# A change to a kernel

A Trainium2 kernel in raw Bass. Each change is traced through the code before it is run; then its result is given, and at the end why.

## The inputs

From the reference program:

~~~python
D_MODEL = 1024
BATCH = 1
SEQ = 256
DEPTH = 1
N_META = 16
EPS = 1e-6
BLOCK = 128
D_RNN = D_MODEL
RG_BLOCKS = 8
RG_BS = D_RNN // RG_BLOCKS
CONV_W = 4
RG_C = 8.0
MLA_HEADS = 16
Q_LORA = 384
KV_LORA = 256
QK_NOPE = 64
QK_ROPE = 32
V_DIM = 64
ROPE_BASE = 10000.0
PEER_HEADS = 8
PEER_NKEYS = 128
PEER_EXPERTS = PEER_NKEYS * PEER_NKEYS
PEER_QDIM = 256
PEER_TOPK = 16
IN_SIZES = (D_RNN, D_RNN, Q_LORA, KV_LORA, QK_ROPE, D_MODEL, D_MODEL)
IN_SPLITS = tuple(int(s) for s in np.cumsum(IN_SIZES)[:-1])
D_IN = int(sum(IN_SIZES))
DEPTH_2 = 2
N_A_LAYERS = DEPTH_2 // 2
N_B_LAYERS = DEPTH_2 - N_A_LAYERS
D_FF = ((8 * D_MODEL // 3) + 127) // 128 * 128
CONV_WIDTH = 31
HEAD_DIM = 128
N_HEADS = D_MODEL // HEAD_DIM
MOBA_BLOCK = 256
MOBA_TOPK = 3
Q_CHUNK = 32
RMS_EPS = 1e-6
LN_EPS = 1e-5
MACARON_WEIGHT = 0.5
NEG_INF = -1e30
_drawn_inputs = setup_inputs
def setup_inputs(seed=0):
    out = dict(first_inputs(seed))
    for name, value in second_inputs(seed + 1).items():
        if name != "x":
            out[name + "_2"] = value
    return out
def setup_inputs(seed=0):
    import zlib
    import numpy as np
    out = dict(_drawn_inputs(seed))
    spreads = {}
    factors = {'norm1_g': 3.36,
     'rg_ba': 8.0,
     'rg_bx': 6.246,
     'q_norm_g': 6.457,
     'kv_norm_g': 6.664,
     'final_g': 4.05,
     'ffn_norm_post_2': 3.606,
     'mix_norm_pre_2': 3.025,
     'mix_norm_post_2': 2.845,
     'conv_ln_b_2': 2.671,
     'kv_norm_2': 4.657,
     'norm2_g': 5.156,
     'conv_b_in_2': 4.89,
     'conv_b_dw_2': 3.556}
    for name, (base, spread) in spreads.items():
        noise = np.random.default_rng([zlib.crc32(name.encode()), seed]).standard_normal(out[name].shape)
        drawn = base * np.exp(spread * noise) if base else spread * noise
        out[name] = __import__('jax').numpy.asarray(drawn.astype(out[name].dtype))
    for name, factor in factors.items():
        out[name] = (out[name] * factor).astype(out[name].dtype)
    return out
~~~

## The kernel

This version passes the check below. Parts that the changes do not touch are left out, as marked.

~~~python
from contextlib import ExitStack
import numpy as np
import concourse.bass as bass
from concourse import mybir
ACT = mybir.ActivationFunctionType
ALU = mybir.AluOpType
AX = mybir.AxisListType
BF16 = mybir.dt.bfloat16
F32 = mybir.dt.float32
F32R = mybir.dt.float32r
I32 = mybir.dt.int32
U32 = mybir.dt.uint32
D = 1024
NC = D // 128
NMETA = 16
NX = 256
T = NMETA + NX
NFF = 22
HEADS1 = 16
NOPE, ROPE, VD = 64, 32, 64
HEADS2 = 8
PH, PK, NKEY = 8, 16, 128
CW, DWW = 4, 31
SLAB = 8
NRAW, NSPLIT = 3, 4
NPE = 3
LAG = 1
BIG = 1e30
PARAMS = (
# ... lines 30 to 35 left out
PCOL = {}
# ... lines 37 to 40 left out
NPAR = _n
def n_tiles():
    block1 = 8 * (2 + 1 + 3 + 8 + 8 + 8 + 8) + 16 + 3 * 16 + 2 * 8 + 2 * 8 + 3 * 64
    peer = 8 * 16 + 2 * 128 * 8
    block2 = 4 * (8 * 44 + 22 * 8) + 8 * 16 + 64 + 8 * 16 + 64 + 64
    return block1 + peer + block2
NSLAB = -(-n_tiles() // SLAB)
class Queue:
    def __init__(self, engine, sem):
        self.e, self.sem, self.n, self.seen = engine, sem, 0, {}
    def __call__(self, ins):
        ins.then_inc(self.sem, 1)
        self.n += 1
        return (self.sem, self.n)
    def last(self):
        return (self.sem, self.n)
    def wait(self, *tokens):
        for sem, value in tokens:
            if value > self.seen.get(id(sem), 0):
                self.seen[id(sem)] = value
                self.e.wait_ge(sem, value)
class Program:
    def __init__(self, nc, stream):
        self.nc, self.stream = nc, stream
        self.ctx = ExitStack()
        sem = lambda name: self.ctx.enter_context(nc.semaphore(name))
        self.sem = sem
        self.V = Queue(nc.vector, sem("s_dve"))
        self.A = Queue(nc.scalar, sem("s_act"))
        self.P = Queue(nc.tensor, sem("s_pe"))
        self.G = Queue(nc.gpsimd, sem("s_pool"))
        self.S = Queue(nc.sync, sem("s_sp"))
        self.order = []
        self.PS = self.ctx.enter_context(nc.psum_tensor("PS", [128, 8, 512], F32))
        self.free = [[] for _ in range(8)]
        self.cnt = 0
    def sb(self, name, shape, dt=F32, ctx=None, side="left"):
        return (ctx or self.ctx).enter_context(self.nc.sbuf_tensor(name, shape, dt, side=side))
    def load(self, dst, src, queue=None):
        sem = self.sem(f"s_ld{self.cnt}")
        self.cnt += 1
        (queue or self.S).e.dma_start(dst, src).then_inc(sem, 16)
        return (sem, 16)
    def fence(self):
        ends = [q.last() for q in (self.V, self.A, self.P, self.G)]
        for q in (self.V, self.A, self.G):
            q.wait(*ends)
    def bank(self, b):
        self.P.wait(*self.free[b])
        self.free[b] = []
        return self.PS[:, b, :]
    def ring_init(self):
        nc = self.nc
        self.raw = [self.sb(f"raw{i}", [128, SLAB * 128]) for i in range(NRAW)]
        self.whi = [self.sb(f"whi{i}", [128, SLAB * 128], F32R) for i in range(NSPLIT)]
        self.wlo = [self.sb(f"wlo{i}", [128, SLAB * 128], F32R) for i in range(NSPLIT)]
        self.s_raw = [self.sem(f"s_raw{i}") for i in range(NRAW)]
        self.hi_tok, self.lo_tok, self.used = {}, {}, {}
        self.pos, self.ready, self.lo_next = 0, 0, 0
    def fetch(self, s):
        if s >= NSLAB:
            return
        if s >= NRAW:
            self.S.wait(self.lo_tok[s - NRAW])
        self.S.e.dma_start(self.raw[s % NRAW][:, :], self.stream[s]).then_inc(self.s_raw[s % NRAW], 16)
    def landed(self, s):
        return (self.s_raw[s % NRAW], 16 * (s // NRAW + 1))
    def split_hi(self, s):
        self.A.wait(self.landed(s), *([self.used[s - NSPLIT]] if s >= NSPLIT else []))
        self.hi_tok[s] = self.A(self.nc.scalar.activation(self.whi[s % NSPLIT][:, :], self.raw[s % NRAW][:, :], ACT.Copy))
    def split_lo(self, s):
        hi, lo = self.whi[s % NSPLIT], self.wlo[s % NSPLIT]
        self.V.wait(self.landed(s), self.hi_tok[s], *([self.used[s - NSPLIT]] if s >= NSPLIT else []))
        self.lo_tok[s] = self.V(self.nc.vector.tensor_tensor(lo[:, :], self.raw[s % NRAW][:, :], hi[:, :].bitcast(F32),
                                                             ALU.subtract))
        self.fetch(s + NRAW)
# ... lines 117 to 130 left out
    def tile(self, name, k, c, n=1):
        self.refill()
        s, j = divmod(self.pos, SLAB)
        assert j + n <= SLAB
        for i in range(n):
            self.order.append((name, k, c + i))
        self.P.wait(self.lo_tok[s])
        self.pos += n
        cols = slice(j * 128, (j + n) * 128)
        return self.whi[s % NSPLIT][:, cols], self.wlo[s % NSPLIT][:, cols]
    def tile_end(self, ins):
        if self.pos % SLAB == 0:
            t = self.P(ins)
            self.used[self.pos // SLAB - 1] = t
            return t
        return None
    def mm(self, out, l, r, start, stop):
        return self.nc.tensor.matmul(out, l, r, start=start, stop=stop, skip_group_check=True)
    def mm3(self, out, l, r, start=True, stop=True):
        self.mm(out, l[0], r[0], start, False)
        self.mm(out, l[0], r[1], False, False)
        return self.mm(out, l[1], r[0], False, stop)
    def wmm(self, out, name, k, c, x, start, stop, want=False):
        w = self.tile(name, k, c)
        ins = self.mm3(out, w, x, start, stop)
        t = self.tile_end(ins)
        if want and t is None:
            t = self.P(ins)
        return t
    def act(self, out, in_, func, after=(), **kw):
        self.A.wait(*after)
        return self.A(self.nc.scalar.activation(out, in_, func, **kw))
    def tt(self, out, a, b, op, after=()):
        self.V.wait(*after)
        return self.V(self.nc.vector.tensor_tensor(out, a, b, op))
    def ts(self, out, a, s1, s2, op0, op1=None, after=()):
        self.V.wait(*after)
        if op1 is None:
            return self.V(self.nc.vector.tensor_scalar(out, a, s1, s2, op0))
        return self.V(self.nc.vector.tensor_scalar(out, a, s1, s2, op0, op1))
    def stt(self, out, a, s, b, op0, op1, after=()):
        self.V.wait(*after)
        return self.V(self.nc.vector.scalar_tensor_tensor(out, a, s, b, op0, op1))
    def lo(self, lo, src, hi, after=()):
        return self.tt(lo, src, hi.bitcast(F32), ALU.subtract, after)
    def colsum(self, b, blocks, n):
        return ColSum(self, b, blocks, n)
    def spread(self, b, col, blocks, after):
        t = None
        for i, (c0, n) in enumerate(blocks):
            t = self.ts(self.diag[i][0:n, 0:n], self.ident[0:n, 0:n], col[0:n, i:i + 1], None, ALU.mult,
                        after=after)
        ps = self.bank(b)
        self.P.wait(t)
        for i, (c0, n) in enumerate(blocks):
            ins = self.mm(ps[:, c0:c0 + n], self.ones[0:n, :], self.diag[i][0:n, 0:n], i == 0, True)
        return self.P(ins)
    def rstd(self, cs, dim, eps, b):
        self.rstd_col(cs, dim, eps)
        return self.spread(b, self.rcol, cs.blocks, [self.rcol_tok])
    def rstd_col(self, cs, dim, eps):
        t = cs.done()
        for c, n, i0 in cs.spans():
            ta = self.act(self.std[0:n, i0:i0 + c], cs.ps[0:n, i0:i0 + c], ACT.Sqrt, after=[t], scale=1.0 / dim,
                          bias=eps[0:n, :])
        self.free[cs.b] = [ta]
        for c, n, i0 in cs.spans():
            self.V.wait(ta)
            self.rcol_tok = self.V(self.nc.vector.reciprocal(self.rcol[0:n, i0:i0 + c], self.std[0:n, i0:i0 + c]))
    def scale_split(self, xs, gs, rb, tmps, his, los, after=()):
        toks, late = [], None
        for x, g, tmp, hi, lo in zip(xs, gs, tmps, his, los):
            t = self.stt(tmp, x, g, rb, ALU.mult, ALU.mult, after=after)
            th = self.act(hi, tmp, ACT.Copy, after=[t, *after])
            if late:
                toks.append(self.lo(*late))
            late = (lo, tmp, hi, [th])
        toks.append(self.lo(*late))
        return toks
class ColSum:
    def __init__(self, pr, b, blocks, n):
        self.pr, self.b, self.blocks, self.n, self.i = pr, b, blocks, n, 0
        self.ps = pr.bank(b)
    def add(self, x, after):
        pr = self.pr
        pr.P.wait(*after)
        for j, (c0, n) in enumerate(self.blocks):
            self.ins = pr.mm(self.ps[0:n, j:j + 1], x[:, c0:c0 + n], pr.ones[:, 0:1],
                             self.i == 0 and j == 0, self.i == self.n - 1)
        self.i += 1
    def done(self):
        assert self.i == self.n
        return self.pr.P(self.ins)
    def spans(self):
        out = []
        for j, (c0, n) in enumerate(self.blocks):
            if out and out[-1][1] == n:
                out[-1] = (out[-1][0] + 1, n, out[-1][2])
            else:
                out.append((1, n, j))
        return out
XB = [(0, 128), (128, 128)]
TB = [(0, 128), (128, 128), (256, 16)]
def build(nc, stream, params, consts, xt, mt, keys, out, stop=None):
    pr = Program(nc, stream)
    V, A, P, G, S = pr.V, pr.A, pr.P, pr.G, pr.S
    sb, act, tt, ts, stt, lo = pr.sb, pr.act, pr.tt, pr.ts, pr.stt, pr.lo
    vec = nc.vector
    H = sb("H", [128, NC, T])
# ... lines 240 to 242 left out
    pr.ones, pr.ident = ones[:, :], con[:, :]
    pr.diag = [sb(f"diag{i}", [128, 128])[:, :] for i in range(3)]
    pr.std = sb("std", [128, 4])[:, :]
    pr.rcol = sb("rcol", [128, 4])[:, :]
    eps6 = sb("eps6", [128, 1])[:, :]
    eps5 = sb("eps5", [128, 1])[:, :]
    half = sb("half", [128, 4 * NC])
    pr.ring_init()
    X = [H[:, c, NMETA:T] for c in range(NC)]
# ... lines 252 to 263 left out
    def finish():
        V.wait(*[q.last() for q in (V, A, P, G)])
        t = V(vec.memset(pr.std[:, 0:1], 0.0))
        S.wait(t)
        t = pr.load(out, H[:, :, NMETA:T])
        S.wait(t)
        return pr.order
# ... lines 271 to 279 left out
def block1(pr, env):
    nc, V, A, P, G, S = pr.nc, pr.V, pr.A, pr.P, pr.G, pr.S
    act, tt, ts, stt, lo = pr.act, pr.tt, pr.ts, pr.stt, pr.lo
    H, X, col, consts, eps6 = env["H"], env["X"], env["col"], env["consts"], env["eps6"]
    vec = nc.vector
    ctx = ExitStack()
    sb = lambda name, shape, dt=F32: pr.sb(name, shape, dt, ctx)
    nh, nl = sb("nh", [128, NC, T], F32R), sb("nl", [128, NC, T], F32R)
    R = sb("R", [128, NC, T])
    XR = sb("XR", [128, NC, CW - 1 + T])
    XC = sb("XC", [128, NC, T])
# ... lines 291 to 299 left out
    oh, ol = sb("oh", [128, NC, NX], F32R), sb("ol", [128, NC, NX], F32R)
# ... lines 301 to 330 left out
    pr.free[7] = [ntok[-1]]
# ... lines 332 to 361 left out
        t1 = act(ckv[:, m, :], banks[m][:, 0:T], ACT.Copy, after=[done[m]])
        t2 = act(R[:, m, :], banks[m][:, 0:T], ACT.Square, after=[done[m], ntok[-1]])
        pr.free[m] = [t2]
# ... lines 365 to 368 left out
    pr.free[2] = [t]
# ... lines 370 to 381 left out
    pr.free[7] = [kvtok[-1]]
    qsum = pr.colsum(6, XB, 3)
    for m in range(3):
        t1 = act(cq[:, m, :], banks[3 + m][:, 0:NX], ACT.Copy, after=[done[3 + m]])
        t2 = act(R[:, 2 + m, 0:NX], banks[3 + m][:, 0:NX], ACT.Square, after=[done[3 + m]])
# ... lines 387 to 392 left out
    pr.free[7] = [qtok[-1]]
# ... lines 394 to 402 left out
        ps = pr.bank(br)[:, 0:T]
        tr = pr.wmm(ps, "rg_wa", m, 0, xc, True, True, want=True)
        t = act(R[:, m, :], ps, ACT.Sigmoid, after=[tr, qtok[-1], kvtok[-1]], bias=col("ba", m))
        pr.free[br] = [t]
        gtok["r", m] = t
        ps = pr.bank(bi)[:, 0:T]
        ti = pr.wmm(ps, "rg_wx", m, 0, xc, True, True, want=True)
        gtok["pe", m] = ti
        wait = [ti] + ([gtok["ix", m - 2]] if m >= 2 else [])
        ti = act(isig[:, m % 2, :], ps, ACT.Sigmoid, after=wait, bias=col("bx", m))
        pr.free[bi] = [ti]
        gtok["ix", m] = tt(XC[:, m, :], XC[:, m, :], isig[:, m % 2, :], ALU.mult, after=[ti])
        gtok["t", m] = act(XR[:, m, 0:T], R[:, m, :], ACT.Tanh, after=[t, gtok["c", m]], scale=ls[:, 9, m:m + 1])
    for m in range(NC):
        ps = pr.bank(m % 2)[:, 0:T]
# ... lines 418 to 424 left out
        gtok["c", m] = t
        wait = [t] + ([gtok["pe", m - 2]] if m >= 2 else [])
        th = act(xch[:, m % 2, :], XC[:, m, :], ACT.Copy, after=wait)
        gtok["x", m] = lo(xcl[:, m % 2, :], XC[:, m, :], xch[:, m % 2, :], [th, *wait])
# ... lines 429 to 433 left out
    ps = {ig: pr.bank(n) for n, ig in enumerate(vb)}
    for k in range(2):
        for g in range(2):
            w = pr.tile("ukv_v", k, 4 * g, 4)
# ... lines 438 to 445 left out
        pr.free[b] = [t_v]
# ... lines 447 to 449 left out
        for _ in range(n):
# ... lines 451 to 463 left out
    def project_k(h):
        ps = pr.bank(3)[:, 0:T]
        for k in range(2):
            t = pr.wmm(ps, "ukv_k", k, h // 2, kvn[k], k == 0, k == 1, want=k == 1)
        for j in range(2):
            s = (h + j) % 4
            wait = [t, t_kr] + ([s_done[h + j - 4]] if h + j >= 4 else [])
            th = act(Kh[0:64, s, :], ps[64 * j:64 * j + 64, :], ACT.Copy, after=wait)
            ktok[h + j] = lo(Kl[0:64, s, :], ps[64 * j:64 * j + 64, :], Kh[0:64, s, :], [th, *wait])
        pr.free[3] = [ktok[h + 1]]
    def project_q(h):
        ps = pr.bank(2)[:, 0:NX]
        for k in range(3):
            if h == 0:
                P.wait(qtok[k])
            t = pr.wmm(ps, "uq", k, h, qn[k], k == 0, k == 2, want=k == 2)
        wait = [s_done[h - 2]] if h >= 2 else []
        t = tt(qs[:, h % 2, :], ps, qtab[:, :], ALU.mult, after=[t, t_qt, *([qtk[h - 2]] if h >= 2 else [])])
        pr.free[2] = [t]
        th = act(qh[:, h % 2, :], qs[:, h % 2, :], ACT.Copy, after=[t, *wait])
        qtk[h] = lo(ql[:, h % 2, :], qs[:, h % 2, :], qh[:, h % 2, :], [th, *wait])
    seg = [NX, T]
    ptok = {"PT": [], "o": None}
    def scores(h):
        P.wait(qtk[h], ktok[h])
        for i in range(2):
            n = seg[i]
            ps = pr.bank(4 + i)[:, 0:n]
            c = slice(128 * i, 128 * i + 128)
            ins = pr.mm3(ps, (qh[:, h % 2, c], ql[:, h % 2, c]), (Kh[:, h % 4, 0:n], Kl[:, h % 4, 0:n]))
            s_done[h, i] = P(ins)
        s_done[h] = s_done[h, 1]
# ... lines 496 to 520 left out
        wait = [t] + ([ptok["O", h - 1]] if h else [])
# ... lines 522 to 524 left out
        pr.free[6] = [c]
        d = lo(PTl[0:16, 512:640], b7[0:16, 256:384], PTh[0:16, 512:640], [b])
        ptok["PT", h] = d
        pr.free[7] = [d]
    def outputs(h):
        ps = pr.bank(7)
# ... lines 531 to 535 left out
        ins = pr.mm3(ps[:, 128:256], (Vh[0:16, 2, c], Vl[0:16, 2, c]), (PTh[0:16, 512:640], PTl[0:16, 512:640]),
                     False, True)
# ... lines 538 to 542 left out
        pr.free[7] = [ptok["o"]]
    def rnn(h):
        if h < NC:
            m = h
            ta = act(R[:, m, :], R[:, m, :], ACT.Exp, after=[gtok["t", m]], scale=ls[:, 8, m:m + 1])
            t = tt(isig[:, m % 2, :], R[:, m, :], R[:, m, :], ALU.mult, after=[ta, gtok["ix", NC - 1]])
            gtok["s"] = stt(XR[:, m, 0:T], isig[:, m % 2, :], 1.0, XR[:, m, 0:T], ALU.add, ALU.mult, after=[t])
        if h == NC - 1:
# ... lines 551 to 558 left out
    for h in range(HEADS1):
# ... lines 560 to 569 left out
        outputs(h)
    ends = [fill["tok"]]
    t_ga = act(gate[2][:, :, :], gate[2][:, :, :], ACT.Sigmoid, after=ends)
    t_gr = act(gate[1][:, :, :], gate[1][:, :, :], ACT.Sigmoid, after=ends)
    t_ge = act(gate[0][:, :, :], gate[0][:, :, :], ACT.Gelu_apprx_tanh, after=ends)
    last_n1 = P.last()
    P.wait(ptok["o"])
    for m in range(NC):
        b = m % 6
        ps = pr.bank(b)[:, 0:NX]
        for k in range(NC):
            t = pr.wmm(ps, "w_attn_out", k, m, (oh[:, k, :], ol[:, k, :]), k == 0, k == NC - 1, want=k == NC - 1)
        t = tt(gate[2][:, m, :], ps, gate[2][:, m, :], ALU.mult, after=[t, t_ga])
        pr.free[b] = [t]
        t = tt(gate[0][:, m, :], gate[0][:, m, :], XR[:, m, NMETA:T], ALU.mult, after=[t_ge, gtok["h"]])
        th = act(nh[:, m, 0:NX], gate[0][:, m, :], ACT.Copy, after=[t, last_n1])
        t_hr = lo(nl[:, m, 0:NX], gate[0][:, m, :], nh[:, m, 0:NX], [th])
    att_read = P.last()
    P.wait(t_hr)
    mtok = []
    for m in range(NC):
        b = (m + 2) % 6
        ps = pr.bank(b)[:, 0:NX]
        for k in range(NC):
            t = pr.wmm(ps, "w_rnn_out", k, m, (nh[:, k, 0:NX], nl[:, k, 0:NX]), k == 0, k == NC - 1, want=k == NC - 1)
        t = tt(gate[1][:, m, :], ps, gate[1][:, m, :], ALU.mult, after=[t, t_gr])
        pr.free[b] = [t]
        t = tt(gate[1][:, m, :], gate[1][:, m, :], gate[2][:, m, :], ALU.add, after=[t])
        th = act(oh[:, m, :], gate[1][:, m, :], ACT.Copy, after=[t, att_read])
        mtok.append(lo(ol[:, m, :], gate[1][:, m, :], oh[:, m, :], [th]))
    xt = []
    for m in range(NC):
        b = (m + 4) % 6
        ps = pr.bank(b)[:, 0:NX]
        for k in range(NC):
            P.wait(mtok[k])
            t = pr.wmm(ps, "w_out", k, m, (oh[:, k, :], ol[:, k, :]), k == 0, k == NC - 1, want=k == NC - 1)
        xt.append(tt(X[m], X[m], ps, ALU.add, after=[t]))
        pr.free[b] = [xt[-1]]
    pr.xtok = xt
    ctx.close()
    pr.fence()
def norm_x(pr, X, xtok, sq, gs, eps, dst, b_sum=6, b_r=7, after=()):
    cs = pr.colsum(b_sum, XB, NC)
    for c in range(NC):
        t = pr.act(sq[:, c, :], X[c], ACT.Square, after=[xtok[c], *after])
        cs.add(sq[:, c, :], [t])
    rt = pr.rstd(cs, D, eps, b_r)
    rb = pr.PS[:, b_r, 0:NX]
    out = []
    for g, (h, l, tmp) in zip(gs, dst):
        out.append(pr.scale_split(X, g, rb, [tmp[:, c, :] for c in range(NC)], [h[:, c, :] for c in range(NC)],
                                  [l[:, c, :] for c in range(NC)], after=[rt, *after]))
    pr.free[b_r] = [out[-1][-1]]
    return out
def peer(pr, env):
    nc, V, A, P, G, S = pr.nc, pr.V, pr.A, pr.P, pr.G, pr.S
    act, tt, ts, stt, lo = pr.act, pr.tt, pr.ts, pr.stt, pr.lo
    X, col, consts, eps6, keys = env["X"], env["col"], env["consts"], env["eps6"], env["keys"]
    vec = nc.vector
    NU = 2 * PH
    right = ExitStack()
    left = ExitStack()
    cact = pr.sb("act", [128, NKEY * NX], F32, right, side="right")
    n2ctx = ExitStack()
    nh = pr.sb("n2h", [128, NC, NX], F32R, n2ctx, side="right")
    nl = pr.sb("n2l", [128, NC, NX], F32R, n2ctx, side="right")
    SCR = 80
    at = [SCR * NX]
    def scr(n, dt=F32):
        a = cact[:, at[0]:at[0] + n]
        at[0] += n
        return a.bitcast(dt) if dt is not F32 else a
    sc = scr(2 * NU * NKEY).rearrange("p (a u n) -> p a u n", a=2, u=NU)
    t12 = scr(2 * NU * PK).rearrange("p (a u n) -> p a u n", a=2, u=NU)
    i12 = scr(2 * NU * PK, U32).rearrange("p (a u n) -> p a u n", a=2, u=NU)
    f12 = scr(2 * NU * PK).rearrange("p (a u n) -> p a u n", a=2, u=NU)
    cand = [scr(256) for _ in range(2)]
    cand2 = [scr(256) for _ in range(2)]
    rep = [scr(128) for _ in range(2)]
    top = scr(NU * PK).rearrange("p (u n) -> p u n", u=NU)
    sel = scr(NU * PK, U32).rearrange("p (u n) -> p u n", u=NU)
    sab = [scr(NU * PK, U32).rearrange("p (u n) -> p u n", u=NU) for _ in range(2)]
    fab = [scr(NU * PK).rearrange("p (u n) -> p u n", u=NU) for _ in range(2)]
    hot = scr(4 * PK * PK).rearrange("p (u j a) -> p u j a", u=4, j=PK)
    iab = [scr(NU * PK).rearrange("p (u n) -> p u n", u=NU) for _ in range(2)]
    gs = scr(NU * PK).rearrange("p (u n) -> p u n", u=NU)
    gsum = scr(NU)
    io128 = scr(NKEY)
    io16 = io128[:, 0:PK]
    kraw = scr(2 * NKEY).rearrange("p (a n) -> p a n", a=2)
    sqs = cact[:, 0:NC * NX].rearrange("p (c t) -> p c t", c=NC)
    assert at[0] <= NKEY * NX
    n2tok = norm_x(pr, X, pr.xtok, sqs, [[col("g2", c) for c in range(NC)]], eps6, [(nh, nl, sqs)])[0]
    n2 = [(nh[:, c, :], nl[:, c, :]) for c in range(NC)]
    wq = ExitStack()
    kh = pr.sb("kh", [128, 2, NKEY], F32R, wq)
    kl = pr.sb("kl", [128, 2, NKEY], F32R, wq)
    q2h = pr.sb("q2h", [128, 2, NX], F32R, wq)
    q2l = pr.sb("q2l", [128, 2, NX], F32R, wq)
# ... lines 670 to 672 left out
    t_key = lo(kl[:, :, :], kraw, kh[:, :, :], [t])
    io = pr.load(io128, consts["iota"], A)
    tok = {}
    jobs = []
    def stage1(a, m):
        us = [m, PH + m]
        t = {}
        for u in us:
            V.wait(tok["sc", a, m])
            t[u] = V(vec.max(t12[:, a, u, 0:8], sc[:, a, u, :]))
        for u in us:
            V.wait(t[u])
            V(vec.max_index(i12[:, a, u, 0:8], t12[:, a, u, 0:8], sc[:, a, u, :]))
        yield
        for j, u in enumerate(us):
            V.wait(tok.get(("rep", j), t[u]))
            t[u] = V(vec.match_replace(rep[j], t12[:, a, u, 0:8], sc[:, a, u, :], -3.0e38))
        for j, u in enumerate(us):
            V.wait(t[u])
            t[u] = V(vec.max(t12[:, a, u, 8:16], rep[j]))
        for j, u in enumerate(us):
            V.wait(t[u])
            tok["rep", j] = V(vec.max_index(i12[:, a, u, 8:16], t12[:, a, u, 8:16], rep[j]))
        yield
    def stage2():
        t_f = V(vec.tensor_copy(f12[:, :, :, :], i12[:, :, :, :]))
        yield
        for u0 in range(0, NU, 2):
            us = [u0, u0 + 1]
            t = {}
            for j, u in enumerate(us):
                c4 = cand[j].rearrange("p (a b) -> p a b", a=PK)
                t[j] = tt(c4, t12[:, 0, u, :].unsqueeze(2).broadcast_to([128, PK, PK]),
                          t12[:, 1, u, :].unsqueeze(1).broadcast_to([128, PK, PK]), ALU.add, after=[V.last()])
            for j, u in enumerate(us):
                V.wait(t[j])
                t[j] = V(vec.max(top[:, u, 0:8], cand[j]))
            yield
            for j, u in enumerate(us):
                V.wait(t[j])
                V(vec.max_index(sel[:, u, 0:8], top[:, u, 0:8], cand[j]))
            for j, u in enumerate(us):
                t[j] = V(vec.match_replace(cand2[j], top[:, u, 0:8], cand[j], -3.0e38))
            yield
            for j, u in enumerate(us):
                V.wait(t[j])
                t[j] = V(vec.max(top[:, u, 8:16], cand2[j]))
            for j, u in enumerate(us):
                V.wait(t[j])
                V(vec.max_index(sel[:, u, 8:16], top[:, u, 8:16], cand2[j]))
            yield
        t = tt(gs[:, :, :], top[:, :, :], top[:, :, 0:1].broadcast_to([128, NU, PK]), ALU.subtract, after=[V.last()])
        ta = act(gs[:, :, :], gs[:, :, :], ACT.Exp, after=[t])
        t1 = ts(sab[0][:, :, :], sel[:, :, :], 4, None, ALU.logical_shift_right)
        t2 = ts(sab[1][:, :, :], sel[:, :, :], 15, None, ALU.bitwise_and)
        V.wait(t2)
        for a in range(2):
            t = V(vec.tensor_copy(fab[a][:, :, :], sab[a][:, :, :]))
        yield
        V.wait(ta)
        t1 = V(vec.tensor_reduce(gsum, gs[:, :, :], AX.X, ALU.add))
        V.wait(t1)
        t1 = V(vec.reciprocal(gsum, gsum))
        tok["gs"] = tt(gs[:, :, :], gs[:, :, :], gsum.unsqueeze(2).broadcast_to([128, NU, PK]), ALU.mult, after=[t1])
        yield
        V.wait(t, t_f, io)
        sh = [128, 4, PK, PK]
        for a in range(2):
            for u in range(0, NU, 4):
                t = tt(hot[:, :, :, :], fab[a][:, u:u + 4, :].unsqueeze(3).broadcast_to(sh),
                       io16.unsqueeze(1).unsqueeze(1).broadcast_to(sh), ALU.is_equal, after=[V.last()])
                yield
                t = tt(hot[:, :, :, :], hot[:, :, :, :], f12[:, a, u:u + 4, :].unsqueeze(2).broadcast_to(sh), ALU.mult,
                       after=[t])
                yield
                V.wait(t)
                tok["i"] = V(vec.tensor_reduce(iab[a][:, u:u + 4, :], hot[:, :, :, :], AX.X, ALU.add))
                yield
    def background():
        for a, m in order_a:
            yield from stage1(a, m)
        V.wait(V.last())
        yield from stage2()
    order_a = [(a, m) for m in range(PH) for a in range(2)]
    bg = background()
    qt = {}
    P.wait(t_key)
    groups = [order_a[0:5]] + [[x] for x in order_a[5:]]
    def key_scores(i, a, m, bank):
        ps = pr.bank(bank)[:, 0:256]
        P.wait(qt[i])
        for blk in range(2):
            c = slice(128 * blk, 128 * blk + 128)
            ins = pr.mm3(ps[:, c], (q2h[:, i % 2, c], q2l[:, i % 2, c]), (kh[:, a, :], kl[:, a, :]))
        t = P(ins)
        qt["s", i] = t
        t = act(sc[:, a, m:NU:PH, :], ps.rearrange("p (b n) -> p b n", b=2), ACT.Copy, after=[t])
        pr.free[bank] = [t]
        tok["sc", a, m] = t
    i = 0
    for gi, grp in enumerate(groups):
        bs = [(i + j) % 5 for j in range(len(grp))]
        pss = [pr.bank(b)[:, 0:NX] for b in bs]
        done = []
        for k in range(NC):
            P.wait(n2tok[k])
            for (a, m), ps in zip(grp, pss):
                t = pr.wmm(ps, "wq", k, 2 * m + a, n2[k], k == 0, k == NC - 1, want=k == NC - 1)
                if k == NC - 1:
                    done.append(t)
        for (a, m), ps, t, b in zip(grp, pss, done, bs):
            wait = [t] + ([qt["s", i - 2]] if i >= 2 else [])
            th = act(q2h[:, i % 2, :], ps, ACT.Copy, after=wait)
            qt[i] = lo(q2l[:, i % 2, :], ps, q2h[:, i % 2, :], [th, *wait])
            pr.free[b] = [qt[i]]
            if i:
                key_scores(i - 1, *order_a[i - 1], 5 + (i - 1) % 3)
            i += 1
        if i > 6:
            next(bg)
            next(bg)
    key_scores(i - 1, *order_a[i - 1], 5 + (i - 1) % 3)
    wq_end = [q.last() for q in (V, A, P)]
    wq.close()
    iT = [pr.sb(f"iT{a}", [128, NX], BF16, left) for a in range(2)]
    gp = [pr.sb(f"gp{a}", [128, NX], BF16, left) for a in range(3)]
    iorep = pr.sb("iorep", [128, NKEY * 8], BF16, left)
    A.wait(*wq_end)
    V.wait(*wq_end)
    def gather_routes():
        V(vec.tensor_copy(iorep[:, :].rearrange("p (i t) -> p i t", t=8), io128.unsqueeze(2).broadcast_to([128, NKEY, 8])))
        P.wait(tok["i"], tok["gs"])
        for a, src in enumerate((iab[0], iab[1], gs)):
            ps = pr.bank(4 + a)
            for blk in range(2):
                t = P(nc.tensor.transpose(ps[:, 128 * blk:128 * blk + 128],
                                          src[:, PH * blk:PH * blk + PH, :].rearrange("p u n -> p (u n)"), pr.ident))
            if a < 2:
                t = act(iT[a][:, :], ps[:, 0:NX], ACT.Copy, after=[t])
            else:
                r = hot.rearrange("p u j a -> p (u j a)")
                V.wait(t, tok["i"])
                t = V(vec.tensor_copy(gp[0][:, :], ps[:, 0:NX]))
                t = tt(r[:, 0:NX], ps[:, 0:NX], gp[0][:, :], ALU.subtract, after=[t])
                pr.free[6] = [t]
                V.wait(t)
                t2 = V(vec.tensor_copy(gp[1][:, :], r[:, 0:NX]))
                t = tt(r[:, NX:2 * NX], r[:, 0:NX], gp[1][:, :], ALU.subtract, after=[t2])
                V.wait(t)
                t = V(vec.tensor_copy(gp[2][:, :], r[:, NX:2 * NX]))
            if a < 2:
                pr.free[4 + a] = [t]
            tok["T", a] = t
    state = {"bg": True}
    chunk = lambda e: cact[:, e * NX:(e + 1) * NX]
    for e in range(NKEY):
        if e == SCR:
            for _ in bg:
                pass
            gather_routes()
            A.wait(tok["T", 0], tok["T", 1], tok["T", 2])
        b = e % 4
        ps = pr.bank(b)[:, 0:NX]
        for k in range(NC):
            t = pr.wmm(ps, "uT", k, e, n2[k], k == 0, k == NC - 1, want=k == NC - 1)
        t = act(chunk(e), ps, ACT.Gelu_apprx_tanh, after=[t, *n2tok[-1:]])
        pr.free[b] = [t]
        tok["act"] = t
        if e < SCR:
            next(bg, None)
    u_end = P.last()
    n2ctx.close()
    cctx = ExitStack()
    TG = 8
    ohA = [pr.sb(f"ohA{i}", [128, NKEY, TG], BF16, cctx, side="right") for i in range(2)]
    ohB = [[pr.sb(f"ohB{i}{p}", [128, NKEY, TG], BF16, cctx, side="right") for p in range(3)] for i in range(1)] * 2
    oh1 = pr.sb("oh1", [128, NKEY, TG], BF16, cctx, side="right")
    V.wait(u_end, tok["act"])
    V.wait(tok["T", 0], tok["T", 1], tok["T", 2])
    io3 = iorep[:, :].rearrange("p (i t) -> p i t", t=TG)
    cview = cact[:, :].rearrange("p (i t) -> p t i", t=NX)
    used = {}
    shp = [128, NKEY, TG]
    for g in range(NX // TG):
        s = g % 2
        cols = slice(TG * g, TG * g + TG)
        bc = lambda x: x[:, cols].unsqueeze(1).broadcast_to(shp)
        if g >= 2:
            V.wait(used[g - 2])
        ta = tt(ohA[s][:, :, :], bc(iT[1]), io3, ALU.is_equal)
        t1 = tt(oh1[:, :, :], bc(iT[0]), io3, ALU.is_equal, after=[V.last()])
        V.wait(t1)
        if g >= 1:
            V.wait(used[g - 1])
        for p in range(3):
            t1 = tt(ohB[s][p][:, :, :], oh1[:, :, :], bc(gp[p]), ALU.mult)
        P.wait(ta, t1)
        for q in range(TG // 4):
            bk = 4 + (2 * g + q) % 4
            ps = pr.bank(bk)
            for j in range(4):
                x = 4 * q + j
                for p in range(3):
                    ins = pr.mm(ps[:, 128 * j:128 * j + 128], ohA[s][:, :, x], ohB[s][p][:, :, x], p == 0 and j == 0,
                                p == 2)
            t = P(ins)
            t0 = TG * g + 4 * q
            v = cview[:, t0:t0 + 4, :]
            t_c = tt(v, ps.rearrange("p (t i) -> p t i", t=4), v, ALU.mult, after=[t])
            pr.free[bk] = [t_c]
        used[g] = t
    c_end = [t_c, P.last()]
    cctx.close()
    left.close()
    vctx = ExitStack()
    NCF = 3
    ch = pr.sb("ch", [128, NCF, NX], F32R, vctx, side="right")
    cl = pr.sb("cl", [128, NCF, NX], F32R, vctx, side="right")
    A.wait(*c_end)
    V.wait(*c_end)
    pss = [pr.bank(b)[:, 0:NX] for b in range(NC)]
    vt, ct = {}, {}
    def split_coef(e):
        if e >= NKEY:
            return
        wait = [vt[e - NCF]] if e >= NCF else []
        th = act(ch[:, e % NCF, :], chunk(e), ACT.Copy, after=wait)
        ct[e] = lo(cl[:, e % NCF, :], chunk(e), ch[:, e % NCF, :], [th, *wait])
    for e in range(NCF):
        split_coef(e)
    for e in range(NKEY):
        P.wait(ct[e])
        for m in range(NC):
            t = pr.wmm(pss[m], "v", e, m, (ch[:, e % NCF, :], cl[:, e % NCF, :]), e == 0, e == NKEY - 1,
                       want=m == NC - 1 or e == NKEY - 1)
            if e == NKEY - 1:
                vt["out", m] = t
        vt[e] = t
        split_coef(e + NCF)
    pr.xtok = []
    for m in range(NC):
        t = tt(X[m], X[m], pss[m], ALU.add, after=[vt["out", m]])
        pr.free[m] = [t]
        pr.xtok.append(t)
    vctx.close()
    right.close()
    pr.fence()
class PreNorm:
    def __init__(self, pr, X, sq, sets, eps):
        self.pr, self.X, self.sq, self.sets, self.eps = pr, X, sq, sets, eps
        self.toks = [[] for _ in sets]
        self.sqt = []
    def chunk(self, c, xt):
        pr, X = self.pr, self.X
        for i, (g, hi, lo) in enumerate(self.sets[:1]):
            self.split(i, c, xt)
        self.sqt.append(pr.act(self.sq[:, c, :], X[c], ACT.Square, after=[xt]))
    def split(self, i, c, xt):
        pr, X = self.pr, self.X
        g, hi, lo = self.sets[i]
        th = pr.act(hi[:, c, :], X[c], ACT.Copy, after=[xt], scale=g[c])
        self.toks[i].append(pr.stt(lo[:, c, :], X[c], g[c], hi[:, c, :].bitcast(F32), ALU.mult, ALU.subtract, after=[th]))
    def sums(self):
        cs = self.pr.colsum(6, XB, NC)
        for c in range(NC):
            cs.add(self.sq[:, c, :], [self.sqt[c]])
        self.cs = cs
        self.pr.rstd_col(cs, D, self.eps)
    def spread(self, rbs):
        pr = self.pr
        t = pr.spread(7, pr.rcol, XB, [pr.rcol_tok])
        t = pr.act(rbs, pr.PS[:, 7, 0:NX], ACT.Copy, after=[t])
        pr.free[7] = [t]
        return t
def block2(pr, env, stop):
    nc, V, A, P, G, S = pr.nc, pr.V, pr.A, pr.P, pr.G, pr.S
    act, tt, ts, stt, lo = pr.act, pr.tt, pr.ts, pr.stt, pr.lo
    X, col, consts, eps6, eps5, half = env["X"], env["col"], env["consts"], env["eps6"], env["eps5"], env["half"]
    vec = nc.vector
    ctx = ExitStack()
    nh = pr.sb("bnh", [128, NC, NX], F32R, ctx)
    nl = pr.sb("bnl", [128, NC, NX], F32R, ctx)
    F = pr.sb("F", [128, NC, NX], F32, ctx)
    sq = pr.sb("bsq", [128, NC, NX], F32, ctx)
    rbs = pr.sb("rbs", [128, NX], F32, ctx)[:, :]
    n = [(nh[:, c, :], nl[:, c, :]) for c in range(NC)]
    gains = lambda name: [col(name, c) for c in range(NC)]
    halves = lambda i: [half[:, i * NC + c:i * NC + c + 1] for c in range(NC)]
    pre = lambda name: PreNorm(pr, X, sq, [(gains(name), nh, nl)], eps6)
    def groups(p, name, ms, x, bank0, nb, on_done, first=4):
        ms = list(ms)
        bank = lambda i: bank0 + i % nb
        pss = [pr.bank(bank(i))[:, 0:NX] for i in range(first)]
        toks = [None] * first
        for k in range(NC):
            P.wait(p.toks[0][k])
            for i in range(first):
                toks[i] = pr.wmm(pss[i], name, k, ms[i], x[k], k == 0, k == NC - 1, want=k == NC - 1)
        p.sums()
        todo = [(ms[i], pss[i], bank(i), toks[i]) for i in range(first)]
        for i in range(first, len(ms)):
            ps = pr.bank(bank(i))[:, 0:NX]
            for k in range(NC):
                t = pr.wmm(ps, name, k, ms[i], x[k], k == 0, k == NC - 1, want=k == NC - 1)
            if i == first:
                rt = p.spread(rbs)
# ... lines 979 to 982 left out
    def post_norm(gain, x, xtok, weights, kx, follow, bias=None):
        late, cs = None, None
        before = [P.last(), V.last()]
        for m in range(NC):
            b = m % 6
            ps = pr.bank(b)[:, 0:NX]
            for k in range(kx):
                if m == 0:
                    P.wait(xtok[k])
                t = pr.wmm(ps, weights, k, m, x[k], k == 0, k == kx - 1, want=k == kx - 1)
            if late:
                cs = cs or pr.colsum(6, XB, NC)
                cs.add(*late)
            if m == 0:
                act(pr.std[:, 2:3], pr.ones[:, 0:1], ACT.Sqrt, after=[A.last()])
            kw = {"bias": bias[m]} if bias else {}
            late = (sq[:, m, :], [act(sq[:, m, :], ps, ACT.Square, after=[t, *before], **kw)])
# ... lines 1000 to 1002 left out
        rt = pr.rstd(cs, D, eps6, 7)
        rb = pr.PS[:, 7, 0:NX]
        pr.xtok = []
        for c in range(NC):
            u = stt(F[:, c, :], F[:, c, :], gain[c], rb, ALU.mult, ALU.mult, after=[rt, t])
            pr.xtok.append(tt(X[c], X[c], F[:, c, :], ALU.add, after=[u]))
            if follow and c:
                follow.chunk(c - 1, pr.xtok[c - 1])
        pr.free[7] = [pr.xtok[-1]]
        if follow:
            follow.chunk(NC - 1, pr.xtok[-1])
    def final(follow):
        cs = pr.colsum(6, XB, NC)
        for c in range(NC):
            cs.add(sq[:, c, :], [act(sq[:, c, :], X[c], ACT.Square, after=[pr.xtok[c]])])
        rt = pr.rstd(cs, D, eps6, 7)
        for c in range(NC):
            pr.xtok[c] = stt(X[c], X[c], col("gf", c), pr.PS[:, 7, 0:NX], ALU.mult, ALU.mult, after=[rt])
            follow.chunk(c, pr.xtok[c])
        pr.free[7] = [pr.xtok[-1]]
# ... lines 1023 to 1049 left out
        def finish_lo():
            j = st["late"]
            htok[j] = lo(hl[:, j, :], hf[:, j % 3, :], hh[:, j, :], [ended["hi", j]])
# ... lines 1053 to 1057 left out
    def conv(p, follow):
# ... lines 1059 to 1065 left out
        NDG = 2 * DWW
# ... lines 1067 to 1078 left out
        def diagonals(i):
            if i >= NPE * DWW:
                return
            c, k = NC - NPE + i // DWW, i % DWW
            s = i % NDG
            j = k * NC + c
            wait = [dgused[i // DWW - 2]] if i >= NDG else []
            th = act(dgh[:, s, :], pr.ident, ACT.Copy, after=wait, scale=whf[:, j:j + 1])
            G.wait(*wait)
            dg[i] = [th, G(nc.gpsimd.tensor_scalar(dgl[:, s, :], pr.ident, wl[:, j:j + 1], None, ALU.mult))]
        def taps(c):
            t = ts(w[:, c, :], u[:, c, 0:NX], col("wdw", c), col("bdw", c), ALU.mult, ALU.add, after=[st["u", c], t_pad])
            yield
            for k in range(1, DWW):
                t = stt(w[:, c, :], u[:, c, k:k + NX], col("wdw", k * NC + c), w[:, c, :], ALU.mult, ALU.add, after=[t])
                if k == DWW - 1:
                    wt[c] = t
                yield
        running = []
        def run(n):
            for _ in range(n):
                if not running:
                    return
                g = running.pop(0)
                try:
                    next(g)
                    running.insert(1, g)
                except StopIteration:
                    pass
# ... lines 1108 to 1158 left out
        pr.free[6] = [t]
# ... lines 1160 to 1165 left out
        pr.free[7] = [t]
# ... lines 1167 to 1176 left out
        pr.free[7] = [t]
# ... lines 1178 to 1183 left out
    def attention(p, follow):
# ... lines 1185 to 1204 left out
        def k_done(m, ps, b, t, rt):
            wait = [ktok[m - 2]] if m >= 2 else []
            t = tt(ks[:, m % 2, :], ps, rbs, ALU.mult, after=[t, rt, *wait])
            pr.free[b] = [t]
            th = act(Kh[:, m, :], ks[:, m % 2, :], ACT.Copy, after=[t])
            ktok[m] = lo(Kl[:, m, :], ks[:, m % 2, :], Kh[:, m, :], [th])
            p.split(1, m, pr.xtok[m])
# ... lines 1212 to 1216 left out
        ps = {ig: pr.bank(2 + j) for j, ig in enumerate(vb)}
        for k in range(NC):
            for g in range(2):
                w = pr.tile("wv", k, 4 * g, 4)
# ... lines 1221 to 1230 left out
        oh, ol = kvh, kvl
        kv_read = t
        def project_q(h):
            ps = pr.bank(h % 2)[:, 0:NX]
            for k in range(NC):
                P.wait(p.toks[1][k])
                t = pr.wmm(ps, "wq2", k, h, n[k], k == 0, k == NC - 1, want=k == NC - 1)
            old = [qt[h - 2]] if h >= 2 else []
            t = stt(qs[:, h % 2, :], ps, -(128.0 ** -0.5), rbs, ALU.mult, ALU.mult, after=[t, *old])
            pr.free[h % 2] = [t]
            wait = [s_done[h - 2]] if h >= 2 else []
            th = act(qh[:, h % 2, :], qs[:, h % 2, :], ACT.Copy, after=[t, *wait])
            qt[h] = lo(ql[:, h % 2, :], qs[:, h % 2, :], qh[:, h % 2, :], [th, *wait])
        seg = [(0, 128), (128, 256)]
        def scores(h):
            P.wait(qt[h], ktok[h])
            for i, (c0, nn) in enumerate(seg):
                c = slice(128 * i, 128 * i + 128)
                ins = pr.mm3(pr.bank(2 + i)[:, 0:nn], (qh[:, h % 2, c], ql[:, h % 2, c]),
                             (Kh[:, h, 0:nn], Kl[:, h, 0:nn]))
                s_done[h, i] = P(ins)
            s_done[h] = s_done[h, 1]
# ... lines 1253 to 1268 left out
        def transposes(h):
            P.wait(*tk["p", h, 0], *tk["p", h, 1])
            ps = pr.bank(4)
            for j in range(3):
                c = slice(128 * j, 128 * j + 128)
                ins = nc.tensor.transpose(ps[:, c], Pt[:, c], pr.ident)
            t = P(ins)
            tk["T", h] = t
            wait = [t] + ([tk["O", h - 1]] if h else [])
            th = act(PTh[:, :], ps[:, 0:384], ACT.Copy, after=wait)
            tk["PT", h] = lo(PTl[:, :], ps[:, 0:384], PTh[:, :], [th, *wait])
            pr.free[4] = [tk["PT", h]]
        def outputs(h):
            ps = pr.bank(5)
            P.wait(tk["PT", h], t_v)
            c = slice(128 * h, 128 * h + 128)
            pr.mm3(ps[:, 0:256], (Vh[:, 0, c], Vl[:, 0, c]), (PTh[:, 0:256], PTl[:, 0:256]), True, False)
            t = P(pr.mm3(ps[:, 128:256], (Vh[:, 1, c], Vl[:, 1, c]), (PTh[:, 256:384], PTl[:, 256:384]), False, True))
            tk["O", h] = t
            th = act(oh[:, h, :], ps[:, 0:256], ACT.Copy, after=[t, kv_read])
            tk["o", h] = lo(ol[:, h, :], ps[:, 0:256], oh[:, h, :], [th, kv_read])
            pr.free[5] = [tk["o", h]]
# ... lines 1291 to 1350 left out
def lay_stream(order, a):
    m = matrices(a)
    out = np.zeros((NSLAB, 128, SLAB, 128), np.float32)
    for i, (name, k, c) in enumerate(order):
        out[i // SLAB, :, i % SLAB, :] = m[name][128 * k:128 * k + 128, 128 * c:128 * c + 128]
    return out.reshape(NSLAB, 128, SLAB * 128)
# ... lines 1357 to 1373 left out
def constants():
# ... lines 1375 to 1387 left out
    return {
        "ident": np.eye(128, dtype=f), "qtab": qtab.astype(f), "ktab": np.concatenate([cos, sin]).astype(f),
        "mask1": mask1, "alibi": alibi.astype(f), "iota": np.tile(np.arange(NKEY, dtype=f), (128, 1)),
    }
def kernel(**inputs):
# ... lines 1393 to 1397 left out
    def dram(name, shape, dt=F32):
        return nc.dram_tensor(name, shape, dt, kind="ExternalInput").ap()
    def given(name, value):
        arrays[name] = np.ascontiguousarray(value)
        return dram(name, arrays[name].shape, mybir.dt.from_np(arrays[name].dtype))
# ... lines 1403 to 1408 left out
    out = nc.dram_tensor("out", (128, NC, NX), F32, kind="ExternalOutput").ap()
# ... lines 1410 to 1415 left out
~~~

## The check

Each version is built for the chip and then run in the instruction-level simulator with its race detector on. The run must end, and the outputs must be finite and agree with the reference within bounds. A version can fail by a data race, a semaphore race, a deadlock, NaN or inf, wrong values, a read of memory that it has not written, or a refusal by the build. The simulator fills memory that was never written with NaN and refuses most reads of bytes that still belong to an earlier tile. The race detector takes semaphore waits and drains, with what follows from them, as order. Queue order serves between TensorE's matmuls and transposes, except in the row-tile case below; on another engine it does not order a compute instruction's write after an earlier compute instruction's read, whatever the distance. It also counts as data races, when nothing orders them, two engines on one PSUM bank and 32-partition quadrant, reads included; two matmuls from different row tiles of one tiling mode into one bank and quadrant; and two Pool instructions in which different Q7 cores both read or both write the same 16 partitions, the cores being counted from each operand's start partition. A wait on an engine's compute instruction covers its earlier compute instructions. Most reads of SBUF or PSUM bytes last written under another tensor's name are refused, padding included.

## Change 1, to the kernel above

~~~diff
--- before.py
+++ after.py
@@ -634,7 +634,7 @@
     n2ctx = ExitStack()
     nh = pr.sb("n2h", [128, NC, NX], F32R, n2ctx, side="right")
     nl = pr.sb("n2l", [128, NC, NX], F32R, n2ctx, side="right")
-    SCR = 80
+    SCR = NKEY // 2
     at = [SCR * NX]
     def scr(n, dt=F32):
         a = cact[:, at[0]:at[0] + n]
@@ -794,13 +794,17 @@
     key_scores(i - 1, *order_a[i - 1], 5 + (i - 1) % 3)
     wq_end = [q.last() for q in (V, A, P)]
     wq.close()
+    HK = NKEY // 2
+    TG = 8
     iT = [pr.sb(f"iT{a}", [128, NX], BF16, left) for a in range(2)]
     gp = [pr.sb(f"gp{a}", [128, NX], BF16, left) for a in range(3)]
-    iorep = pr.sb("iorep", [128, NKEY * 8], BF16, left)
+    iorep = pr.sb("iorep", [128, NKEY * TG], BF16, left)
+    oh1 = pr.sb("oh1", [128, HK, TG], BF16, left)[:, :, :]
+    io3 = iorep[:, :].rearrange("p (i t) -> p i t", t=TG)
     A.wait(*wq_end)
     V.wait(*wq_end)
     def gather_routes():
-        V(vec.tensor_copy(iorep[:, :].rearrange("p (i t) -> p i t", t=8), io128.unsqueeze(2).broadcast_to([128, NKEY, 8])))
+        t = V(vec.tensor_copy(io3, io128.unsqueeze(2).broadcast_to([128, NKEY, TG])))
         P.wait(tok["i"], tok["gs"])
         for a, src in enumerate((iab[0], iab[1], gs)):
             ps = pr.bank(4 + a)
@@ -809,6 +813,7 @@
                                           src[:, PH * blk:PH * blk + PH, :].rearrange("p u n -> p (u n)"), pr.ident))
             if a < 2:
                 t = act(iT[a][:, :], ps[:, 0:NX], ACT.Copy, after=[t])
+                pr.free[4 + a] = [t]
             else:
                 r = hot.rearrange("p u j a -> p (u j a)")
                 V.wait(t, tok["i"])
@@ -816,21 +821,70 @@
                 t = tt(r[:, 0:NX], ps[:, 0:NX], gp[0][:, :], ALU.subtract, after=[t])
                 pr.free[6] = [t]
                 V.wait(t)
-                t2 = V(vec.tensor_copy(gp[1][:, :], r[:, 0:NX]))
-                t = tt(r[:, NX:2 * NX], r[:, 0:NX], gp[1][:, :], ALU.subtract, after=[t2])
+                t = V(vec.tensor_copy(gp[1][:, :], r[:, 0:NX]))
+                t = tt(r[:, NX:2 * NX], r[:, 0:NX], gp[1][:, :], ALU.subtract, after=[t])
                 V.wait(t)
                 t = V(vec.tensor_copy(gp[2][:, :], r[:, NX:2 * NX]))
-            if a < 2:
-                pr.free[4 + a] = [t]
             tok["T", a] = t
-    state = {"bg": True}
     chunk = lambda e: cact[:, e * NX:(e + 1) * NX]
+    cview = cact[:, :].rearrange("p (i t) -> p t i", t=NX)
+    NG = NX // TG
+    def coefs(half, ohA, ohB):
+        i0 = half * HK
+        ctk = {}
+        def onehots(g):
+            if g >= NG:
+                return
+            s = g % 2
+            bc = lambda x, n: x[:, TG * g:TG * g + TG].unsqueeze(1).broadcast_to([128, n, TG])
+            if g >= 2:
+                V.wait(ctk["pe", g - 2])
+            tt(ohA[s], bc(iT[1], NKEY), io3, ALU.is_equal)
+            t = tt(oh1, bc(iT[0], HK), io3[:, i0:i0 + HK, :], ALU.is_equal, after=[V.last()])
+            V.wait(t)
+            for p in range(3):
+                t = tt(ohB[s][p], oh1, bc(gp[p], HK), ALU.mult)
+            ctk["oh", g] = t
+        def multiply(g):
+            v = cview[:, TG * g:TG * g + TG, i0:i0 + HK]
+            ps = pr.PS[:, 4 + g % 4, :].rearrange("p (t i) -> p t i", t=TG)
+            tok["coef"] = tt(v, ps, v, ALU.mult, after=[ctk["pe", g], tok["act"]])
+            pr.free[4 + g % 4] = [tok["coef"]]
+        onehots(0)
+        for g in range(NG):
+            if g:
+                multiply(g - 1)
+            onehots(g + 1)
+            s = g % 2
+            ps = pr.bank(4 + g % 4)
+            P.wait(ctk["oh", g])
+            for x in range(TG):
+                for p in range(3):
+                    ins = pr.mm(ps[:, HK * x:HK * x + HK], ohA[s][:, :, x], ohB[s][p][:, :, x], p == 0 and x == 0, p == 2)
+            ctk["pe", g] = P(ins)
+            tok["C"] = ctk["pe", g]
+            yield
+        multiply(NG - 1)
+        yield
+    TAIL = NKEY - 16
+    assert at[0] <= TAIL * NX
+    bf = cact[:, TAIL * NX:].bitcast(BF16)
+    part = lambda o, n: bf[:, o * TG:(o + n) * TG].rearrange("p (i t) -> p i t", t=TG)
+    cgen = None
     for e in range(NKEY):
-        if e == SCR:
+        if e == HK:
             for _ in bg:
                 pass
             gather_routes()
             A.wait(tok["T", 0], tok["T", 1], tok["T", 2])
+            V.wait(tok["T", 0], tok["T", 1], tok["T", 2])
+            cgen = coefs(0, [part(s * NKEY, NKEY) for s in range(2)],
+                         [[part(2 * NKEY + (3 * s + p) * HK, HK) for p in range(3)] for s in range(2)])
+        if e == TAIL:
+            for _ in cgen:
+                pass
+            cgen = None
+            A.wait(tok["C"], tok["coef"])
         b = e % 4
         ps = pr.bank(b)[:, 0:NX]
         for k in range(NC):
@@ -838,59 +892,21 @@
         t = act(chunk(e), ps, ACT.Gelu_apprx_tanh, after=[t, *n2tok[-1:]])
         pr.free[b] = [t]
         tok["act"] = t
-        if e < SCR:
+        if e < HK:
             next(bg, None)
+        elif cgen and (e - HK) * 2 % 3 < 2:
+            next(cgen, None)
     u_end = P.last()
     n2ctx.close()
-    cctx = ExitStack()
-    TG = 8
-    ohA = [pr.sb(f"ohA{i}", [128, NKEY, TG], BF16, cctx, side="right") for i in range(2)]
-    ohB = [[pr.sb(f"ohB{i}{p}", [128, NKEY, TG], BF16, cctx, side="right") for p in range(3)] for i in range(1)] * 2
-    oh1 = pr.sb("oh1", [128, NKEY, TG], BF16, cctx, side="right")
-    V.wait(u_end, tok["act"])
-    V.wait(tok["T", 0], tok["T", 1], tok["T", 2])
-    io3 = iorep[:, :].rearrange("p (i t) -> p i t", t=TG)
-    cview = cact[:, :].rearrange("p (i t) -> p t i", t=NX)
-    used = {}
-    shp = [128, NKEY, TG]
-    for g in range(NX // TG):
-        s = g % 2
-        cols = slice(TG * g, TG * g + TG)
-        bc = lambda x: x[:, cols].unsqueeze(1).broadcast_to(shp)
-        if g >= 2:
-            V.wait(used[g - 2])
-        ta = tt(ohA[s][:, :, :], bc(iT[1]), io3, ALU.is_equal)
-        t1 = tt(oh1[:, :, :], bc(iT[0]), io3, ALU.is_equal, after=[V.last()])
-        V.wait(t1)
-        if g >= 1:
-            V.wait(used[g - 1])
-        for p in range(3):
-            t1 = tt(ohB[s][p][:, :, :], oh1[:, :, :], bc(gp[p]), ALU.mult)
-        P.wait(ta, t1)
-        for q in range(TG // 4):
-            bk = 4 + (2 * g + q) % 4
-            ps = pr.bank(bk)
-            for j in range(4):
-                x = 4 * q + j
-                for p in range(3):
-                    ins = pr.mm(ps[:, 128 * j:128 * j + 128], ohA[s][:, :, x], ohB[s][p][:, :, x], p == 0 and j == 0,
-                                p == 2)
-            t = P(ins)
-            t0 = TG * g + 4 * q
-            v = cview[:, t0:t0 + 4, :]
-            t_c = tt(v, ps.rearrange("p (t i) -> p t i", t=4), v, ALU.mult, after=[t])
-            pr.free[bk] = [t_c]
-        used[g] = t
-    c_end = [t_c, P.last()]
-    cctx.close()
-    left.close()
     vctx = ExitStack()
     NCF = 3
+    ohA = [pr.sb(f"ohA{i}", [128, NKEY, TG], BF16, vctx, side="right")[:, :, :] for i in range(2)]
+    ohB = [[pr.sb(f"ohB{i}{p}", [128, HK, TG], BF16, vctx, side="right")[:, :, :] for p in range(3)] for i in range(2)]
     ch = pr.sb("ch", [128, NCF, NX], F32R, vctx, side="right")
     cl = pr.sb("cl", [128, NCF, NX], F32R, vctx, side="right")
-    A.wait(*c_end)
-    V.wait(*c_end)
-    pss = [pr.bank(b)[:, 0:NX] for b in range(NC)]
+    A.wait(u_end, tok["coef"])
+    V.wait(u_end, tok["act"])
+    pss = [pr.bank(m // 2)[:, NX * (m % 2):NX * (m % 2) + NX] for m in range(NC)]
     vt, ct = {}, {}
     def split_coef(e):
         if e >= NKEY:
@@ -900,22 +916,31 @@
         ct[e] = lo(cl[:, e % NCF, :], chunk(e), ch[:, e % NCF, :], [th, *wait])
     for e in range(NCF):
         split_coef(e)
+    cgen = coefs(1, ohA, ohB)
     for e in range(NKEY):
+        if e == HK - NCF:
+            for _ in cgen:
+                pass
+            A.wait(tok["coef"])
+            V.wait(tok["coef"])
         P.wait(ct[e])
         for m in range(NC):
-            t = pr.wmm(pss[m], "v", e, m, (ch[:, e % NCF, :], cl[:, e % NCF, :]), e == 0, e == NKEY - 1,
+            t = pr.wmm(pss[m], "v", e, m, (ch[:, e % NCF, :], cl[:, e % NCF, :]), e == 0 and m % 2 == 0, e == NKEY - 1,
                        want=m == NC - 1 or e == NKEY - 1)
             if e == NKEY - 1:
                 vt["out", m] = t
         vt[e] = t
         split_coef(e + NCF)
+        if e < HK - NCF and e % 2 == 0:
+            next(cgen, None)
     pr.xtok = []
     for m in range(NC):
-        t = tt(X[m], X[m], pss[m], ALU.add, after=[vt["out", m]])
-        pr.free[m] = [t]
+        t = tt(X[m], X[m], pss[m], ALU.add, after=[vt["out", m | 1]])
+        pr.free[m // 2] = [t]
         pr.xtok.append(t)
     vctx.close()
     right.close()
+    left.close()
     pr.fence()
 class PreNorm:
     def __init__(self, pr, X, sq, sets, eps):
~~~

### Trace

1. Hunks in order.
- H1: `SCR` 80→64; scratch starts at float 64·256 = 16384 of `cact`.
- H2: `HK`=64, `TG`=8; `oh1` [128,64,8] bf16 moves to the left side; `io3` view of `iorep`.
- H3: `pr.free[4+a]` moved inside `a < 2`; `t2` renamed `t`.
- H4: generator `coefs(half, ohA, ohB)`: one-hots on V, matmuls into banks 4..7, in-place multiply of half the chunks. Half 0 runs inside the uT loop, with one-hots in `bf`, a bf16 view of `cact` from chunk `TAIL`=112.
- H5: old coefficient block and its waits removed; `ohA`, `ohB`, `ch`, `cl` allocated right; `pss` packs 8 outputs into banks 0..3.
- H6: half 1 interleaved with the v loop; `start` only for even m; final adds wait `vt["out", m|1]`; `left.close()` moved.

2. Scratch extent. sc 4096, t12/i12/f12 1536, cand 512, cand2 512, rep 256, top 256, sel 256, sab 512, fab 512, hot 1024, iab 512, gs 256, gsum 16, io128 128, kraw 256: 10640 floats. End 27024 ≤ 112·256 = 28672; the assert holds. `bf` has 4096 floats = 8192 bf16; parts need (256+6·64)·8 = 5120. Every offset is even. V writes each part before PE reads it, under the name `act`.

3. Space. During uT: left gains 1 KiB (`oh1`). In the v phase: left stays (1+1.5+2+1 = 5.5 KiB), right has ohA 4, ohB 6, ch/cl 6 KiB over `cact`: 21.5 KiB. The uT phase holds n2h/n2l 16 + left 5.5 = 21.5 KiB, against 20.5 before; the earlier wq phase holds 16 + 2 (kh, kl) + 4 (q2h, q2l) = 22 KiB and passed. Both new peaks lie under it.

4. Gelu into chunks 64.. overwrites scratch. Are scratch readers done? `A.wait(tok["T",2])` is V's last gather instruction, which covers the `io128` copy, all of bg and the `hot` reads. PE's transposes of iab/gs are covered by `tok["T",a]`, which follow `t`. A's own Exp on `gs` is waited on by V (`V.wait(ta)`) before `tok["T",2]`. `kraw` was last read before `wq_end`. The bg generator now gets 64 steps and is drained at e=64.

5. First `onehots(0)`. `V.wait(tok["T",0..2])` at e==HK orders the reads of `iT`, `gp` and, since `tok["T",2]` is later on V, `io3`. The write to `ohA[0]` in the tail: any earlier accessor? `sqs` is floats 0..2048 and scratch ends at 27024, so none within `cact`; block1's accesses come before `pr.fence()`. `oh1` sits on former wq bytes; `V.wait(*wq_end)` precedes.

6. `oh1` reuse. Its write has `after=[V.last()]`, the `ohA` instruction, covering the three earlier `ohB` reads; `V.wait(t)` precedes the new reads. `ohA[s]`/`ohB[s]` rewrite for g≥2 waits `ctk["pe", g-2]`. Trip g=1: `multiply(0)`, then `onehots(2)` waits `ctk["pe",0]`, set in trip 0; slot 0 rewritten after PE's group 0. Trip g=31: `onehots(32)` returns. `P.wait(ctk["oh", g])` is the last ohB write and covers `ohA`.

7. Banks 4..7 in half 0. Trip 0: `bank(4)` waits A's iT copy; bank 5 likewise; bank 6 waits `pr.free[6]`, V's subtract; bank 7 waits the last `key_scores` copy on it (i-1=14: 5+2). Trip g=4: `bank(4)` waits `multiply(0)`'s token, set in trip 1. `multiply(g)` waits `ctk["pe", g]` and runs while PE writes bank 4+(g+1)%4 or 0..3. One `start` per bank (x==0, p==0), columns 64x..64x+63 disjoint: the Trainium skill's PSUM page says later groups in disjoint columns find their bits clear and overwrite. All 512 columns are written. The view [p,8,64] matches `v`.

8. `multiply` against A. It touches chunks 0..63 and waits `tok["act"]`, at least chunk 64's Gelu, covering 0..63. A concurrently writes chunks 65..111. In `cview[:, t, 0:64]` addresses are i·256+t < 16384, disjoint. Successive multiplies use different token columns.

9. Pacing. (e−64)·2 mod 3 gives 0, 2, 1: two of three, so 32 steps over e=64..111; the drain at 112 issues `multiply(31)`. `A.wait(tok["C"], tok["coef"])` then covers PE's reads of the tail and V's writes there before Gelu of chunk 112. Deadlock? In step g PE waits `ctk["oh", g]`, issued earlier on V; V waits only on PE, A and its own tokens already issued. All tokens come from traced instructions, so waits point backward in program order and no cycle forms.

10. Removed `c_end` waits. New `ohA/ohB/ch/cl` lie on n2h/n2l bytes, last read by PE's uT matmuls. `u_end = P.last()` is the token of e=127, k=7. Both A and V wait on it. A's `split_coef(0)` reads chunk 0: written by V's multiplies, covered by `A.wait(tok["coef"])`. V's `lo` reads chunk 0 too: it waits `th`, which follows that wait on A; and `tok["act"]` (chunk 127) follows the wait at e=112. A's own Gelu writes of 0..63 precede the multiplies, ordered through the same token.

11. `pss`: `pr.bank(m//2)` called twice; the first call waits the Gelu tokens of e=124..127. At e=0: m=0 `start` clears bank 0 and writes columns 0..255 with three matmuls; m=1 without `start` overwrites 256..511 then accumulates. No later `start` hits banks 0..3; half 1's starts go to banks 4..7. `skip_group_check=True` is in `mm`.

12. Half 1. New `ctk`. Fresh buffers are written by V before PE reads. The first `oh1` write has `V.last()`. Banks 4..7 free tokens come from half 0's multiplies 28..31. `multiply` touches chunks 64..127, waits `tok["act"]` (chunk 127). Is the tail's one-hot content gone? Gelu overwrote 112..127. Steps at e=0,2,…,60: 31; the drain at e=61 runs trip 31 and `multiply(31)`. `split_coef(e+3)` at e=60 reads chunk 63, half 0; at e=61 it reads chunk 64, after `A.wait(tok["coef"])` and `V.wait`. Correct boundary.

13. Values. The old matmul gave out[j,i] over i=0..127 with `oh1` on `iT[0]`; now i0..i0+63 through `io3[:, i0:i0+HK, :]`, multiplied into `cview[:, t, i0+i]`. Same product, same three bf16 parts.

14. Final adds. m=0 waits `vt["out",1]`, the last write to bank 0; tokens exist for all m at e=127 through `want`. PE then writes banks 1..3 only. `pr.free[m//2]` ends on the odd m's later V token. `left.close()` after `right.close()`: other side, and nothing was opened left since `wq.close()`. `fence` follows. Weight tile order is unchanged; `refill` is left out.

15. No fault found. The riskiest new access is Gelu writing chunk 112 over one-hots read by PE, closed by `A.wait(tok["C"], tok["coef"])`; next is the shared-bank accumulation, closed by `e == 0 and m % 2 == 0`. The forecast is a pass.

Verdict before the run: it passes the check (chance of passing: 82 in 100).

### Result

The version passed the check.

## Why change 1 passed

A near version failed with a data race:

~~~text
PsumBankConflict: PSUM bank conflict (core 0): DVE READ(PS) and the earlier PE WRITE(PS) both use PSUM bank 0, partitions 0-31, and nothing orders them: the earlier instruction is PE instruction #10294 and engine DVE is only synchronized with PE instructions through #10291.
Prior Instruction I-16916 :  PE Matmult out=[dt.float32@PS_set+256:[[4096, 128], [1, 256]]] in=[dt.float32r@ch_set+256:[[768, 128], [1, 256]], dt.float32r@wlo1_set+128:[[1024, 128], [1, 128]]] start_tensor_calc=False stop_tensor_calc=True tile_size=(128, 128) tile_position=(0, 0)  update:S[s_pe]++1
[cut]
~~~

From that version to this one:

~~~diff
--- before.py
+++ after.py
@@ -936,5 +936,5 @@
     pr.xtok = []
     for m in range(NC):
-        t = tt(X[m], X[m], pss[m], ALU.add, after=[vt["out", m]])
+        t = tt(X[m], X[m], pss[m], ALU.add, after=[vt["out", m | 1]])
         pr.free[m // 2] = [t]
         pr.xtok.append(t)
~~~

The change packs eight v outputs into four banks: `pss = [pr.bank(m // 2)[:, NX * (m % 2):NX * (m % 2) + NX] ...]`, so m=0 and m=1 share bank 0. The deciding rule is in the check and in the Trainium skill's "PSUM — Partial Sum Buffer": two engines on one bank and quadrant collide even at disjoint columns, so the guard goes by bank, not address.

`after=[vt["out", m | 1]]` makes each add wait for the odd output's last matmul, the last write to that bank. The near version waits on `vt["out", m]`. For m=0 that ends at PE #10291, while m=1's three `mm3` matmuls run on to #10294. The message's prior instruction I-16916 writes `PS_set+256` from `ch_set+256` (slot 127 % 3 = 1) and `wlo1_set+128` with stop set: the last matmul of e=127, m=1. The DVE read is cut from the message; the code leaves one DVE read of bank 0 that is not ordered after that matmul, on the line that differs: `tt(X[m], X[m], pss[m], ALU.add, ...)` for m=0.

Before the change `vt["out", m]` sufficed, because each output had its own bank. By the skill page such a collision gives error status and mostly wrong read data on trn2; not run on a chip.

The trace in hindsight. The forecast was right. Step 14 decided it: "m=0 waits `vt["out",1]`, the last write to bank 0". Step 15 did not list that read among its two riskiest accesses, though the near version fails there. One clause of step 14 is false as written: "nothing was opened left since `wq.close()`". `iT`, `gp`, `iorep` and `oh1` are opened on the left side after it; they belong to `left` itself, so the conclusion about `left.close()` stands. Step 3 did not form the space total and rested on a comparison with the wq phase; step 14 noted that `refill` is left out. The pass settles both for the build and simulator, along with the single-`start` sharing of steps 7 and 11 under simulated written-bits.

To carry over. When a change packs two matmul outputs into one PSUM bank and 32-partition quadrant, check that every VectorE or ScalarE read of either half waits on the last matmul into the whole bank that is not itself made to wait for that read, not only the one into its own columns.
